# A change to a kernel

A Trainium2 kernel in Tile for eight cores. Each change is traced through the code before it is run; then its result is given, and at the end why.

## The inputs

From the reference program:

~~~python
D_MODEL = 1024
BATCH = 1
SEQ = 256
DEPTH = 2
CHUNK = 64
PLE_DIM = 256
EPS = 1e-6
N_EVEN = (DEPTH + 1) // 2
N_ODD = DEPTH // 2
MIX_WIDTH = D_MODEL
A_HEADS = 8
A_HEAD_DIM = MIX_WIDTH // 2 // A_HEADS
A_WIDTH = A_HEADS * A_HEAD_DIM
GMLP_BLOCK = 128
B_WIDTH = MIX_WIDTH - A_WIDTH
CONV_W = 3
AB_IN = 2 * A_WIDTH + 3 * B_WIDTH
C_HEAD_DIM = 128
C_HEADS = D_MODEL // C_HEAD_DIM
C_WIDTH = C_HEADS * C_HEAD_DIM
D_FF = ((8 * D_MODEL // 3 + 127) // 128) * 128
N_EXPERTS = 8
TOP_K = 2
E_FF = 7 * D_MODEL // 2
kernel_name = "hybrid_gmlp_shortconv_hgrn2_moe_trunk"
_drawn_inputs = setup_float32
def setup_float32(seed: int = 0) -> dict:
    key = jax.random.key(0)
    ks = iter(jax.random.split(key, 32))
    f32 = jnp.float32
    def nrm(shape, scale):
        return jax.random.normal(next(ks), shape, f32) * scale
    return {
        "x": nrm((BATCH, SEQ, D_MODEL), 1.0),
        "p": nrm((DEPTH, BATCH, SEQ, PLE_DIM), 1.0),
        "norm_g": 1.0 + nrm((DEPTH, 4, D_MODEL), 0.1),
        "w_in_ab": nrm((N_EVEN, D_MODEL, AB_IN), D_MODEL ** -0.5),
        "a_ln_g": 1.0 + nrm((N_EVEN, A_WIDTH), 0.1),
        "a_ln_b": nrm((N_EVEN, A_WIDTH), 0.1),
        "a_ws": nrm((N_EVEN, A_HEADS, GMLP_BLOCK, GMLP_BLOCK), GMLP_BLOCK ** -0.5),
        "a_bs": 1.0 + nrm((N_EVEN, A_HEADS, GMLP_BLOCK), 0.1),
        "b_conv": nrm((N_EVEN, CONV_W, B_WIDTH), CONV_W ** -0.5),
        "w_out_ab": nrm((N_EVEN, MIX_WIDTH, D_MODEL), MIX_WIDTH ** -0.5),
        "ffn_w_gu": nrm((N_EVEN, D_MODEL, 2 * D_FF), D_MODEL ** -0.5),
        "ffn_w_down": nrm((N_EVEN, D_FF, D_MODEL), D_FF ** -0.5),
        "w_in_c": nrm((N_ODD, D_MODEL, 4 * C_WIDTH), D_MODEL ** -0.5),
        "lb_param": nrm((DEPTH, C_WIDTH), 0.5),
        "c_onorm_g": 1.0 + nrm((N_ODD, C_WIDTH), 0.1),
        "w_out_c": nrm((N_ODD, C_WIDTH, D_MODEL), C_WIDTH ** -0.5),
        "w_router": nrm((N_ODD, D_MODEL, N_EXPERTS), D_MODEL ** -0.5),
        "b_router": nrm((N_ODD, N_EXPERTS), 0.01),
        "e_w_gu": nrm((N_ODD, N_EXPERTS, D_MODEL, 2 * E_FF), D_MODEL ** -0.5),
        "e_w_down": nrm((N_ODD, N_EXPERTS, E_FF, D_MODEL), E_FF ** -0.5),
        "ple_w_proj": nrm((DEPTH, PLE_DIM, D_MODEL), PLE_DIM ** -0.5),
        "ple_w_gate": nrm((DEPTH, D_MODEL, D_MODEL), D_MODEL ** -0.5),
    }
def setup_float32(seed=0):
    import zlib
    import numpy as np
    out = dict(_drawn_inputs(seed))
    spreads = {}
    factors = {}
    for name, (base, spread) in spreads.items():
        noise = np.random.default_rng([zlib.crc32(name.encode()), seed]).standard_normal(out[name].shape)
        drawn = base * np.exp(spread * noise) if base else spread * noise
        out[name] = __import__('jax').numpy.asarray(drawn.astype(out[name].dtype))
    for name, factor in factors.items():
        out[name] = (out[name] * factor).astype(out[name].dtype)
    return out
def setup_inputs():
    return {k: jnp.asarray(v).astype(jnp.bfloat16) for k, v in setup_float32(0).items()}
~~~

## The kernel

This version passes the check below. Lines that stand in the diff are not repeated here, as marked.

~~~python
import numpy as np
import ml_dtypes
from concourse import mybir
import concourse.bass as bass
BF = mybir.dt.bfloat16
F16 = mybir.dt.float16
F32 = mybir.dt.float32
ACT = mybir.ActivationFunctionType
ALU = mybir.AluOpType
EPS = 1e-6
SC = 1.0 / 32.0
CAP = 96
GROUPS = [list(range(8))]
LEVELS = [64, 32, 16, 8, 4, 2, 1]
def input_shard_spec():
    c8 = ("core_a", "core_b", "hbm")
    return {
        "e_w_gu": (None, c8, None, None),
        "e_w_down": (None, c8, None, None),
        "ffn_w_down": (None, c8, None),
    }
def _consts():
    ar = np.arange(128)
    cols = {}
    cols["ident"] = np.eye(128)
    cols["s1"] = (ar[:, None] == ar[None, :] - 1) * 1.0
    cols["s2"] = (ar[:, None] == ar[None, :] - 2) * 1.0
    cols["x1"] = (ar[:, None] == ar[None, :] + 127) * 1.0
    cols["x2"] = (ar[:, None] == ar[None, :] + 126) * 1.0
    ms = []
    for h in LEVELS:
        same = (ar[:, None] // (2 * h)) == (ar[None, :] // (2 * h))
        ms.append(same & ((ar[:, None] // h) % 2 == 0) & ((ar[None, :] // h) % 2 == 1))
    ms.append(ar[:, None] == ar[None, :])
    cols["mask"] = np.concatenate([m * 1.0 for m in ms], 1)
    cols["tri"] = (ar[:, None] <= ar[None, :]) * 1.0
    cols["ones"] = np.ones((128, 128))
    m32 = np.arange(32)
    for b in range(2):
        cols[f"f{b}"] = ((ar[:, None] % 16 == m32[None, :] % 16) & (m32[None, :] // 16 == b)) * 1.0
    cols["iota"] = np.tile(np.arange(256), (128, 1)) * 1.0
    off, o = {}, 0
    for k, v in cols.items():
        off[k] = (o, o + v.shape[1])
        o += v.shape[1]
    arr = np.concatenate(list(cols.values()), 1).astype(ml_dtypes.bfloat16)
    blk = ((ar[:, None] % 32) == (ar[None, :] % 32)).astype(np.float32)
    return arr, off, blk
def kernel(tc, ins, outs):
    nc = tc.nc
    pid = nc.sync.partition_id()
    out = outs[0]
    carr, coff, cblk = _consts()
    cten = nc.inline_tensor(carr, "consts_bf")
    bten = nc.inline_tensor(cblk, "consts_blk")
    V, S, T, G = nc.vector, nc.scalar, nc.tensor, nc.gpsimd
    from contextlib import ExitStack
    with ExitStack() as es:
        P = es.enter_context(tc.sbuf_pool(name="main", bufs=1))
        W = es.enter_context(tc.sbuf_pool(name="wts", bufs=1))
        PS = es.enter_context(tc.psum_pool(name="ps", bufs=8))
        def ps(shape, dt=F32, name="ps"):
            return PS.tile(shape, dt, name=name, tag="ps")
        cur = [P]
        def sb(shape, dt=F32, name=None, tag=None, bufs=1):
            return cur[0].tile(shape, dt, name=name, tag=tag or name, bufs=bufs)
        def sbm(shape, dt=F32, name=None, tag=None, bufs=1):
            return P.tile(shape, dt, name=name, tag=tag or name, bufs=bufs)
        phase = ExitStack()
        def next_phase(name):
# ... lines 71 to 77 stand in the diff
            if gate[0] is not None:
# ... lines 79 to 89 stand in the diff
        w_in, w_gu = w_ingu[:, :, 0:320], w_ingu[:, :, 320:1024]
        wab = ins["w_in_ab"][0].rearrange("(k p) n -> p k n", p=128)
        for j in range(5):
            ld(w_in[:, :, j * 64:(j + 1) * 64], wab[:, :, bass.ds(pid * 64 + j * 512, 64)])
        ws = sb([128, 128], BF, "ws")
        ld(ws[:], ins["a_ws"][0, bass.ds(pid, 1), :, :].rearrange("a i j -> (a i) j"))
        bs_b = sb([128, 1], BF, "bs_b")
        ld(bs_b[:], ins["a_bs"][0, bass.ds(pid, 1), :].rearrange("a (i o) -> (a i) o", o=1))
        lnr = sb([128, 5, 64], BF, "lnr")
# ... lines 99 to 131 stand in the diff
        def load_egu(g):
            egt[g] = w16(f"egu{g}", [128, 8, 2, 512])
            for u in range(2):
                for hk in range(2):
                    ld(egt[g][:, hk * 4:hk * 4 + 4, u, :], egu[:, hk * 4:hk * 4 + 4, u * 3584 + g * 512:u * 3584 + (g + 1) * 512])
        def load_edn(g):
            n = 8 if g < 3 else 4
# ... lines 139 to 183 stand in the diff
            return f"{s}_{cnt[0]}"
        mhalf = sbm([128, 2], F32, "mhalf")
        V.memset(mhalf[:], -0.5)
# ... lines 187 to 200 stand in the diff
            pt = ps([128, 2, 128], F16)
            for j in range(2):
                T.transpose(pt[:, j, :], src[:, j * 128:(j + 1) * 128], idh[:])
            o = sb([128, 256], F16, nm("spT"), "spT", 3)
            lastT[0] = V.tensor_copy(o[:], pt[:].rearrange("p a b -> p (a b)"))
            return o
        def sp_matmul(lhs_of_k, nk, w):
            pt = ps([128, 256])
            for k in range(nk):
                for q in range(4):
# ... lines 211 to 227 stand in the diff
            for b in range(2):
                for q in range(4):
# ... lines 230 to 238 stand in the diff
            th = sb([128, 256], F32, nm("th"), "th", 2)
            S.activation(out=th[:], in_=gp[:], func=ACT.Tanh, scale=0.5)
            t = sb([128, 256], F32, nm("t"), "tnorm", 2)
            V.scalar_tensor_tensor(out=t[:], in0=th[:], scalar=1.0, in1=pph[l][:], op0=ALU.add, op1=ALU.mult)
            o = sbm([128, 256], F32, name)
            V.tensor_tensor(out=o[:], in0=t[:], in1=x2[:], op=ALU.add)
            return o
        pt = ps([128, 64], BF)
        T.transpose(pt[:], ng_rows[:], C("ident")[0:64, 0:64])
        ngT = sb([128, 8], F32, "ngT")
        V.tensor_copy(ngT[:], pt[:, 0:8])
        ss0 = sb([128, 2], F32, "ss0")
        junk0 = sb([128, 1024], F32, "junk0")
        for b in range(2):
            S.activation(out=junk0[:], in_=x_tok[:, b, :], func=ACT.Square, scale=1.0 / 32.0, accum_out=ss0[:, b:b + 1])
        rs0 = sb([128, 2], F32, "rs0")
        rsq(rs0[:], ss0[:])
        xn = sb([128, 2, 1024], F16, "xn")
        V.tensor_scalar(out=xn[:, 0, :], in0=x_tok[:, 0, :], scalar1=rs0[:, 0:1], scalar2=None, op0=ALU.mult)
        S.activation(out=xn[:, 1, :], in_=x_tok[:, 1, :], func=ACT.Copy, scale=rs0[:, 1:2])
        xgT = sb([128, 8, 256], F16, "xgT")
        for half in range(2):
            pt = ps([128, 4, 256], F16)
            for k4 in range(4):
                k = half * 4 + k4
                for b in range(2):
                    T.transpose(pt[:, k4, b * 128:(b + 1) * 128], xn[:, b, k * 128:(k + 1) * 128], idh[:])
            V.tensor_tensor(out=xgT[:, half * 4:half * 4 + 4, :], in0=pt[:],
                            in1=ngT[:, half * 4:half * 4 + 4].unsqueeze(2).to_broadcast([128, 4, 256]), op=ALU.mult)
        pt = ps([128, 128], BF)
        T.transpose(pt[:], ws[:], C("ident"))
        wsT = sb([128, 128], F16, "wsT")
        V.tensor_scalar(out=wsT[:], in0=pt[:], scalar1=SC, scalar2=None, op0=ALU.mult)
        V.memset(wsT[64:128, 0:64], 0.0)
        bs_c = sb([128, 1], F32, "bs_c")
        V.tensor_scalar(out=bs_c[:], in0=bs_b[:], scalar1=SC, scalar2=None, op0=ALU.mult)
        cw = sb([128, 3, 64], F32, "cw")
        V.tensor_scalar(out=cw[:], in0=lnr[:, 2:5, :], scalar1=SC, scalar2=None, op0=ALU.mult)
        uv = sb([128, 2, 128], F32, "uv")
        y0 = sb([128, 2, 128], F16, "y0")
        xbs = sb([128, 2, 64], F32, "xbs")
        sconv = sb([128, 2, 64], F32, "sconv")
        zs = []
        for b in range(2):
            z = ps([128, 320])
            for k in range(8):
                T.matmul(z[:], lhsT=xgT[:, k, b * 128:(b + 1) * 128], rhs=w_in[:, k, :], start=(k == 0), stop=(k == 7))
            zs.append(z)
            S.activation(out=uv[:, b, :], in_=z[:, 0:128], func=ACT.Gelu_apprx_tanh)
            S.copy(xbs[:, b, :], z[:, 128:192])
            V.tensor_tensor(out=sconv[:, b, :], in0=z[:, 192:256], in1=xbs[:, b, :], op=ALU.mult)
        pc = sb([128, 3, 2, 64], F16, "pc")
        for k in range(3):
            V.tensor_tensor(out=pc[:, k], in0=sconv[:], in1=cw[:, k, :].unsqueeze(1).to_broadcast([128, 2, 64]), op=ALU.mult)
        cv = ps([128, 2, 64])
        T.matmul(cv[:], lhsT=C("ident"), rhs=pc[:, 2], start=True, stop=False)
        T.matmul(cv[:], lhsT=C("s1"), rhs=pc[:, 1], start=False, stop=False)
        T.matmul(cv[:], lhsT=C("s2"), rhs=pc[:, 0], start=False, stop=False)
        T.matmul(cv[:, 1, :], lhsT=C("x1"), rhs=pc[:, 1, 0, :], start=False, stop=False)
        T.matmul(cv[:, 1, :], lhsT=C("x2"), rhs=pc[:, 0, 0, :], start=False, stop=True)
        cvs = sb([128, 2, 64], F32, "cvs")
        S.copy(cvs[:], cv[:])
        vn = sb([128, 2, 64], F32, "vn")
        vst = sb([128, 2, 6], F32, "vst")
        vmv = sb([128, 2, 2], F32, "vmv")
        for b in range(2):
            V.bn_stats(out=vst[:, b, :], in_=uv[:, b, 64:128])
            V.bn_aggr(out=vmv[:, b, :], in_=vst[:, b, :])
        vrs = sb([128, 2], F32, "vrs")
        rsq(vrs[:], vmv[:, :, 1])
        for b in range(2):
            V.tensor_scalar(out=vn[:, b, :], in0=uv[:, b, 64:128], scalar1=vmv[:, b, 0:1], scalar2=vrs[:, b:b + 1],
                            op0=ALU.subtract, op1=ALU.mult)
        vn2 = sb([128, 2, 64], F32, "vn2")
        V.tensor_tensor(out=vn2[:], in0=vn[:], in1=lnr[:, 0, :].unsqueeze(1).to_broadcast([128, 2, 64]), op=ALU.mult)
        vnb = sb([128, 2, 64], F16, "vnb")
        V.tensor_tensor(out=vnb[:], in0=vn2[:], in1=lnr[:, 1, :].unsqueeze(1).to_broadcast([128, 2, 64]), op=ALU.add)
        fp = ps([128, 2, 64])
        T.matmul(fp[:], lhsT=wsT[:], rhs=vnb[:], start=True, stop=True)
# ... lines 318 to 339 stand in the diff
        for mt in range(3):
            n = 128 if mt < 2 else 96
            gp = ps([128, 2, 256])
            for u in range(2):
                for k in range(8):
                    T.matmul(gp[:n, u, :], lhsT=w_gu[:, k, u * 352 + mt * 128:u * 352 + mt * 128 + n], rhs=mov(hg1, k),
                             start=(k == 0), stop=(k == 7))
            sl = sb([128, 256], F32, nm("sl"), "sl", 2)
            S.activation(out=sl[:n], in_=gp[:n, 0, :], func=ACT.Silu)
            nat = "c (s b p) -> c b s p"
            for b in range(2):
# ... lines 351 to 377 stand in the diff
            for hh in range(2):
                pt = ps([128, 512])
                for mt in range(3):
                    n = 128 if mt < 2 else 96
                    T.matmul(pt[:], lhsT=hf[:n, mt, b * 128:(b + 1) * 128], rhs=w_dn[:n, mt, hh * 512:(hh + 1) * 512],
# ... lines 383 to 399 stand in the diff
        lb = sb([128, 1], F32, "lb")
        S.activation(out=lb[:], in_=lbd[:], func=ACT.Sigmoid)
        oml = sb([128, 1], F32, "oml")
        V.tensor_scalar(out=oml[:], in0=lb[:], scalar1=-1.0, scalar2=1.0, op0=ALU.mult, op1=ALU.add)
        qf = ps([128, 2, 256])
        for j in (1, 0):
            for k in range(8):
                T.matmul(qf[:, j, :], lhsT=w_c[:, k, j, :], rhs=mov(hg2, k), start=(k == 0), stop=(k == 7))
        sg = sb([128, 256], F32, "sg")
        S.activation(out=sg[:], in_=qf[:, 1, :], func=ACT.Sigmoid)
        fgt = sb([128, 256], F32, "fgt")
        V.tensor_scalar(out=fgt[:], in0=sg[:], scalar1=oml[:], scalar2=lb[:], op0=ALU.mult, op1=ALU.add)
        kk = sb([128, 256], F32, "kk")
        V.tensor_scalar(out=kk[:], in0=fgt[:], scalar1=-1.0, scalar2=1.0, op0=ALU.mult, op1=ALU.add)
        sq = sb([128, 256], F32, "sq")
        S.activation(out=sq[:], in_=qf[:, 0, :], func=ACT.Sigmoid)
        qq = sb([128, 256], F32, "qq")
        V.tensor_tensor(out=qq[:], in0=sq[:], in1=qf[:, 0, :], op=ALU.mult)
        ig = []
        for b in range(2):
            pt = ps([128, 2, 128])
            for k in range(8):
                T.matmul(pt[:], lhsT=mov(hg2, k)[:, b * 128:(b + 1) * 128], rhs=w_c[:, k, 2:4, :], start=(k == 0), stop=(k == 7))
            ig.append(pt)
        ib = sb([128, 2, 128], F16, "ib")
        gs = sb([128, 2, 128], F32, "gs")
        gs2 = sb([128, 2, 128], F32, "gs2")
        for b in range(2):
            S.activation(out=gs[:, b, :], in_=ig[b][:, 1, :], func=ACT.Sigmoid)
            V.tensor_copy(ib[:, b, :], ig[b][:, 0, :])
            V.scalar_tensor_tensor(out=gs2[:, b, :], in0=gs[:, b, :], scalar=SC, in1=ig[b][:, 1, :], op0=ALU.mult, op1=ALU.mult)
        G.tensor_tensor(out=gs2[:], in0=gs2[:], in1=ong[:].unsqueeze(1).to_broadcast([128, 2, 128]), op=ALU.mult)
        fcl = sb([128, 256], F32, "fcl")
        V.tensor_scalar(out=fcl[:], in0=fgt[:], scalar1=5.5e-20, scalar2=None, op0=ALU.max)
        lf = sb([128, 256], F32, "lf")
        S.activation(out=lf[:], in_=fcl[:], func=ACT.Ln)
        onef = sb([128, 256], F32, "onef")
        G.memset(onef[:], 1.0)
        bc = sb([128, 256], F32, "bc")
        V.tensor_tensor_scan(out=bc[:], data0=onef[:], data1=lf[:], initial=0.0, op0=ALU.mult, op1=ALU.add)
        allv = [128] + LEVELS
        D = sb([128, 2, 8, 128], F32, "Dd")
        E = D
        QT = sb([128, 9, 256], F16, "QT")
        KT = sb([128, 9, 256], F16, "KT")
        G.memset(QT[:], 0.0)
        G.memset(KT[:], 0.0)
        S.copy(QT[:, 8, :], qq[:])
        S.copy(KT[:, 8, :], kk[:])
        for li, h in enumerate(allv):
            n = 128 // h
            bv = bc[:].rearrange("p (n t h) -> p n t h", t=2, h=h)
            ref = bv[:, :, 0, h - 1:h].to_broadcast([128, n, h])
            d0 = D[:, 0, li, :].rearrange("p (n h) -> p n h", h=h)
            d1 = D[:, 1, li, :].rearrange("p (n h) -> p n h", h=h)
            e = V
            e.tensor_tensor(out=d0, in0=ref, in1=bv[:, :, 0, :], op=ALU.subtract)
            e.tensor_tensor(out=d1, in0=bv[:, :, 1, :], in1=ref, op=ALU.subtract)
            if li % 2 == 1:
                S.activation(out=E[:, :, li - 1:li + 1, :], in_=D[:, :, li - 1:li + 1, :], func=ACT.Exp)
        for li, h in enumerate(allv):
            for t, (src, dst) in enumerate(((kk, KT), (qq, QT))):
                e = V if t == 0 or li % 2 == 0 else G
                e.tensor_tensor(out=dst[:, li, :].rearrange("p (n t h) -> p n t h", t=2, h=h)[:, :, t, :],
                                in0=src[:].rearrange("p (n t h) -> p n t h", t=2, h=h)[:, :, t, :],
                                in1=E[:, t, li, :].rearrange("p (n h) -> p n h", h=h), op=ALU.mult)
        ops_ = ps([128, 2, 128])
        Asb = []
        xa = ps([128, 128])
        T.matmul(xa[:], lhsT=KT[:, 0, 0:128], rhs=QT[:, 0, 128:256], start=True, stop=True)
        xab = sb([128, 128], F16, "xab")
        S.copy(xab[:], xa[:])
        mk = C("mask").rearrange("p (l t) -> p l t", l=8)
        for b in range(2):
            As = sb([128, 8, 128], F16, f"As{b}")
            for half in range(2):
                ap_ = ps([128, 4, 128])
                for l4 in range(4):
                    l = 1 + half * 4 + l4
                    T.matmul(ap_[:, l4, :], lhsT=KT[:, l, b * 128:(b + 1) * 128], rhs=QT[:, l, b * 128:(b + 1) * 128], start=True, stop=True)
                V.tensor_tensor(out=As[:, half * 4:half * 4 + 4, :], in0=ap_[:], in1=mk[:, half * 4:half * 4 + 4, :], op=ALU.mult)
            Asb.append(As)
        for b in range(2):
            if b == 1:
                T.matmul(ops_[:, 1, :], lhsT=xab[:], rhs=ib[:, 0, :], start=True, stop=False)
            for l in range(8):
                T.matmul(ops_[:, b, :], lhsT=Asb[b][:, l, :], rhs=ib[:, b, :], start=(l == 0 and b == 0), stop=(l == 7))
        oss = sb([128, 2], F32, "oss")
        ojunk = sb([128, 128], F32, "ojunk")
        for b in range(2):
            S.activation(out=ojunk[:], in_=ops_[:, b, :], func=ACT.Square, scale=128.0 ** -0.5, accum_out=oss[:, b:b + 1])
        ors = sb([128, 2], F32, "ors")
        rsq(ors[:], oss[:])
# ... lines 493 to 508 stand in the diff
            T.matmul(lg[:], lhsT=tv[:, k % 2, k // 2, :], rhs=w_r[:, k, :], start=(k == 0), stop=(k == 7))
        lgs = sb([32, 8], F32, "lgs")
        V.tensor_tensor(out=lgs[:], in0=lg[:], in1=b_r[:], op=ALU.add)
        mx = sb([32, 8], F32, "mx")
        V.max(out=mx[:], in_=lgs[:])
        mid = sb([32, 1], F32, "mid")
        V.tensor_scalar(out=mid[:], in0=mx[:, 0:1], scalar1=mx[:, 1:2], scalar2=-0.5, op0=ALU.add, op1=ALU.mult)
        tg = sb([32, 8], F32, "tg")
        S.activation(out=tg[:], in_=lgs[:], func=ACT.Tanh, bias=mid[:])
        sel = sb([32, 8], F32, "sel")
        V.tensor_scalar(out=sel[:], in0=lgs[:], scalar1=mx[:, 1:2], scalar2=0.5, op0=ALU.is_ge, op1=ALU.mult)
        gate8 = sb([32, 8], F32, "gate8")
        gate_i = V.scalar_tensor_tensor(out=gate8[:], in0=tg[:], scalar=1.0, in1=sel[:], op0=ALU.add, op1=ALU.mult)
        gate[0] = None
        xchg(gts[:], gate8[:], rearrange="R (b p) S -> S (R p) b", sizes=dict(b=2, p=16))
        msk = sb([128, 2], BF, "msk")
        V.tensor_scalar(out=msk[:], in0=gts[:], scalar1=0.0, scalar2=None, op0=ALU.is_gt)
        cum = ps([128, 2])
        T.matmul(cum[:], lhsT=C("tri"), rhs=msk[:], start=True, stop=False)
        T.matmul(cum[:, 1:2], lhsT=C("ones"), rhs=msk[:, 0:1], start=False, stop=True)
        slot = sb([128, 2], F32, "slot")
        V.tensor_tensor(out=slot[:], in0=cum[:], in1=msk[:], op=ALU.mult)
        V.tensor_scalar(out=slot[:], in0=slot[:], scalar1=-1.0, scalar2=None, op0=ALU.add)
        selb = sb([128, 2, CAP], F16, "selb")
        selg = sb([128, 2, CAP], F32, "selg")
        for b in range(2):
            V.tensor_scalar(out=selb[:, b, :], in0=C("iota")[:, 0:CAP], scalar1=slot[:, b:b + 1], scalar2=None, op0=ALU.is_equal)
        V.tensor_copy(selg[:], selb[:])
        gsl = ps([CAP, 1])
        for b in range(2):
            T.matmul(gsl[:], lhsT=selg[:, b, :], rhs=gts[:, b:b + 1], start=(b == 0), stop=(b == 1))
        gsls = sb([CAP, 1], F32, "gsls")
        V.tensor_copy(gsls[:], gsl[:])
        pt = ps([CAP, 2, 128], F16)
        for b in range(2):
            T.transpose(pt[:, b, :], selb[:, b, :], idh[:])
        selT = sb([CAP, 2, 128], F16, "selT")
        V.tensor_copy(selT[:], pt[:])
        xe = sb([128, 8, CAP], F16, "xe")
        for half in range(2):
            pt = ps([128, 4, CAP])
            for k4 in range(4):
                k = half * 4 + k4
                q, j = k // 2, k % 2
                for b in range(2):
# ... lines 554 to 565 stand in the diff
            gp = ps([128, 4, CAP])
            up = ps([128, 4, CAP])
            for i in range(4):
                for u, pp in ((0, gp), (1, up)):
                    for k in range(8):
                        T.matmul(pp[:, i, :], lhsT=wt[:, k, u, i * 128:(i + 1) * 128], rhs=xe[:, k, :], start=(k == 0), stop=(k == 7))
            sl = sb([128, 4, CAP], F32, nm("sle"), "sle", 2)
            S.activation(out=sl[:], in_=gp[:], func=ACT.Silu)
            V.scalar_tensor_tensor(out=he[:, g * 4:g * 4 + 4, :], in0=up[:], scalar=SC, in1=sl[:], op0=ALU.mult, op1=ALU.mult)
        yp = [ps([CAP, 512]) for _ in range(2)]
        for f in range(28):
            for hh in range(2):
                T.matmul(yp[hh][:], lhsT=he[:, f, :], rhs=edt[f // 8][:, f % 8, hh * 512:(hh + 1) * 512], start=(f == 0), stop=(f == 27))
        ye = sb([CAP, 1024], F16, "ye")
        V.tensor_scalar(out=ye[:, 0:512], in0=yp[0][:], scalar1=gsls[:], scalar2=None, op0=ALU.mult)
        S.activation(out=ye[:, 512:1024], in_=yp[1][:], func=ACT.Copy, scale=gsls[:])
        pss = []
        for b in range(2):
            row = []
            for hh in range(2):
                pt = ps([128, 512])
# ... lines 587 to 595 stand in the diff
        fv = fin[:].rearrange("p (q b) c -> p q b c", q=4)
# ... lines 597 to 601 stand in the diff
~~~

## The check

Each version is built for the chip and then run in the instruction-level simulator with its race detector on. The run must end, and the outputs must be finite and agree with the reference within bounds. A version can fail by a data race, a semaphore race, a deadlock, NaN or inf, wrong values, a read of memory that it has not written, or a refusal by the build. The simulator fills memory that was never written with NaN and refuses most reads of bytes that still belong to an earlier tile. Tile gives a tile its slot at its first write; tiles of one tag take their slots in the order in which the code first writes them, while other ready work may be reordered; a deadlock over slots is found when the kernel is built. The race detector takes semaphore waits and drains, with what follows from them, as order. Queue order serves between TensorE's matmuls and transposes, except in the row-tile case below; on another engine it does not order a compute instruction's write after an earlier compute instruction's read, whatever the distance. It also counts as data races, when nothing orders them, two engines on one PSUM bank and 32-partition quadrant, reads included; two matmuls from different row tiles of one tiling mode into one bank and quadrant; and two Pool instructions in which different Q7 cores both read or both write the same 16 partitions, the cores being counted from each operand's start partition. A wait on an engine's compute instruction covers its earlier compute instructions. Most reads of SBUF or PSUM bytes last written under another tensor's name are refused, padding included.

## Change 1, to the kernel above

~~~diff
--- before.py
+++ after.py
@@ -71,7 +71,7 @@
             phase.close()
             cur[0] = phase.enter_context(tc.sbuf_pool(name=name, bufs=1, reuse_waits="tile"))
         def w16(name, shape):
-            return W.tile(shape, BF, name=name, tag="w16", bufs=6)
+            return W.tile(shape, BF, name=name, tag="w16", bufs=7)
         gate = [None]
         def ld(out, in_, eng=None):
             d = (eng or nc.sync).dma_start(out=out, in_=in_)
@@ -79,11 +79,13 @@
                 tc.add_manual_dep(d.ins, gate[0].ins.name, mybir.DependencyInfo(mybir.DependencyClass.Sync, mybir.DependencyReason.DATA),
                                   reason="pace weight loads behind the exchange")
             return d
+        next_phase("ph0")
         x_tok = sb([128, 2, 1024], BF, "x_tok")
         for b in range(2):
             ld(x_tok[:, b, :], ins["x"][0, b * 128:(b + 1) * 128, :])
-        cst = sb([128, carr.shape[1]], BF, "cst")
-        ld(cst[:], cten[:, :])
+        cst = sbm([128, carr.shape[1]], BF, "cst")
+        csplit = coff["mask"][0]
+        ld(cst[:, 0:csplit], cten[:, 0:csplit])
         ng_rows = sb([64, 128], BF, "ng_rows")
         ld(ng_rows[:], ins["norm_g"].rearrange("l i (k c) -> (l i k) c", c=128))
         w_ingu = w16("w_ingu", [128, 8, 1024])
@@ -99,33 +101,39 @@
         ld(lnr[:, 0, :], ins["a_ln_g"][0, bass.ds(pid * 64, 64)].partition_broadcast(128))
         ld(lnr[:, 1, :], ins["a_ln_b"][0, bass.ds(pid * 64, 64)].partition_broadcast(128))
         ld(lnr[:, 2:5, :], ins["b_conv"][0, :, bass.ds(pid * 64, 64)].partition_broadcast(128))
-        w_o = w16("w_o", [128, 8, 1024])
-        ld(w_o[0:64], ins["w_out_ab"][0, 0:512].rearrange("(k p) n -> p k n", p=64))
-        ld(w_o[64:128], ins["w_out_ab"][0, 512:1024].rearrange("(k p) n -> p k n", p=64))
-        blk = sb([128, 128], F32, "blk")
+        ptok = sb([32, 2, 256], BF, "ptok")
+        ld(ptok[:], ins["p"][:, 0, bass.ds(pid * 32, 32), :].rearrange("l m c -> m l c"))
+        w_o = sb([128, 1024], BF, "w_o")
+        ld(w_o[0:64], ins["w_out_ab"][0, bass.ds(pid * 64, 64)])
+        ld(w_o[64:128], ins["w_out_ab"][0, bass.ds(pid * 64 + 512, 64)])
+        proj = w16("proj", [128, 2, 2, 1024])
+        ld(proj[:], ins["ple_w_proj"].rearrange("l (k p) n -> p l k n", p=128))
+        blk = sbm([128, 128], F32, "blk")
         ld(blk[:], bten[:, :])
+        fgu = ins["ffn_w_gu"][0].rearrange("(k p) n -> p k n", p=128)
+        ld(w_gu[:, :, 0:352], fgu[:, :, bass.ds(pid * 352, 352)])
+        gsp = sbm([128, 8, 256], BF, "gsp")
+        for q in range(4):
+            ld(gsp[q * 32:(q + 1) * 32], ins["norm_g"].rearrange("l i (q c) -> q (l i) c", q=4)[q].partition_broadcast(32))
         xs = sb([128, 256], BF, "xs")
         for q in range(4):
             ld(xs[q * 32:(q + 1) * 32, :], ins["x"][0, bass.ds(pid * 32, 32), q * 256:(q + 1) * 256])
-        gsp = sb([128, 8, 256], BF, "gsp")
-        for q in range(4):
-            ld(gsp[q * 32:(q + 1) * 32], ins["norm_g"].rearrange("l i (q c) -> q (l i) c", q=4)[q].partition_broadcast(32))
+        ld(w_gu[:, :, 352:704], fgu[:, :, bass.ds(pid * 352 + 2816, 352)])
         def C(k):
             a, b = coff[k]
             return cst[:, a:b]
-        idh = sb([128, 128], F16, "idh")
+        idh = sbm([128, 128], F16, "idh")
         V.tensor_copy(idh[:], C("ident"))
-        ptok = sb([32, 2, 256], BF, "ptok")
-        proj = sb([128, 2, 2, 1024], BF, "proj")
         w_dnc = w16("w_dnc", [128, 7168])
         w_dn = w_dnc[:, 0:3072].rearrange("p (k n) -> p k n", k=3)
         w_c = w_dnc[:, 3072:7168].rearrange("p (k j n) -> p k j n", k=8, j=4)
         w_pg0 = w16("w_pg0", [128, 8, 1024])
-        w_oc = w16("w_oc", [128, 8, 1024])
-        lbt = sb([128, 2], BF, "lbt")
-        ong = sb([128, 128], BF, "ong")
-        w_r = sb([128, 8, 8], BF, "w_r")
-        b_r = sb([32, 8], BF, "b_r")
+        w_pg1 = sbm([128, 8, 1024], BF, "w_pg1")
+        w_oc = sbm([128, 1024], BF, "w_oc")
+        lbt = sbm([128, 2], BF, "lbt")
+        ong = sbm([128, 128], BF, "ong")
+        w_r = sbm([128, 8, 8], BF, "w_r")
+        b_r = sbm([32, 8], BF, "b_r")
         egu = ins["e_w_gu"][0, 0].rearrange("(k p) n -> p k n", p=128)
         edn = ins["e_w_down"][0, 0].rearrange("(f p) n -> p f n", p=128)
         egt, edt = {}, {}
@@ -139,45 +147,40 @@
             edt[g] = w16(f"edn{g}", [128, n, 1024])
             for a in range(0, n, 4):
                 ld(edt[g][:, a:a + 4, :], edn[:, g * 8 + a:g * 8 + a + 4, :])
-        def loads_ffn():
-            fgu = ins["ffn_w_gu"][0].rearrange("(k p) n -> p k n", p=128)
-            ld(w_gu[:, :, 0:352], fgu[:, :, bass.ds(pid * 352, 352)])
-            ld(w_gu[:, :, 352:704], fgu[:, :, bass.ds(pid * 352 + 2816, 352)])
         def loads_dn():
             ld(w_dn[:, 0:2, :], ins["ffn_w_down"][0, 0:256].rearrange("(k p) n -> p k n", p=128))
             ld(w_dn[0:96, 2, :], ins["ffn_w_down"][0, 256:352])
-            ld(ptok[:], ins["p"][:, 0, bass.ds(pid * 32, 32), :].rearrange("l m c -> m l c"))
-            ld(proj[:], ins["ple_w_proj"].rearrange("l (k p) n -> p l k n", p=128))
-            ld(w_pg0[:], ins["ple_w_gate"][0].rearrange("(k p) n -> p k n", p=128))
+            ld(cst[:, csplit:], cten[:, csplit:])
+        def loads_pg(w, l):
+            for a in (0, 4):
+                ld(w[:, a:a + 4], ins["ple_w_gate"][l].rearrange("(k p) n -> p k n", p=128)[:, a:a + 4])
         def loads_c():
             wcv = ins["w_in_c"][0].rearrange("(k p) n -> p k n", p=128)
             for j in range(4):
                 ld(w_c[:, :, j, :], wcv[:, :, bass.ds(pid * 128 + j * 1024, 128)])
             ld(lbt[:], ins["lb_param"][:, bass.ds(pid * 128, 128)].rearrange("l c -> c l"))
             ld(ong[:], ins["c_onorm_g"][0, bass.ds(pid * 128, 128)].partition_broadcast(128))
-        def loads_oc():
-            ld(w_oc[:], ins["w_out_c"][0].rearrange("(k p) n -> p k n", p=128))
+            ld(w_oc[:], ins["w_out_c"][0, bass.ds(pid * 128, 128), :])
             ld(w_r[:], ins["w_router"][0].rearrange("(k p) e -> p k e", p=128))
             ld(b_r[:], ins["b_router"][0].partition_broadcast(32))
-        yg0 = sb([128, 8, 32], F16, "yg0")
-        hg1 = sb([128, 8, 8, 32], F16, "hg1")
-        rf0 = sb([128, 2, 1024], F16, "rf0")
-        hg2 = sb([128, 8, 8, 32], F16, "hg2")
-        yg1 = sb([128, 8, 32], F16, "yg1")
-        hg3 = sb([128, 8, 256], F16, "hg3")
-        gts = sb([128, 2], F32, "gts")
-        rf1 = sb([128, 2, 1024], F16, "rf1")
-        fin = sb([128, 8, 256], BF, "fin")
+        rfm = sbm([128, 2, 1024], F16, "rfm")
+        hg1 = sbm([128, 8, 8, 32], F16, "hg1")
+        rf0 = sbm([128, 2, 1024], F16, "rf0")
+        hg2 = hg1
+        rfn = rfm
+        hg3 = sbm([128, 8, 256], F16, "hg3")
+        gts = sbm([128, 2], F32, "gts")
+        rf1 = rf0
+        fin = sbm([128, 8, 256], BF, "fin")
         cc = es.enter_context(tc.collective(
             replica_groups=GROUPS, sems=9,
-            shared_outs=[t[:] for t in (yg0, hg1, rf0, hg2, yg1, hg3, gts, rf1, fin)]))
+            shared_outs=[t[:] for t in (rfm, hg1, rf0, hg3, gts, fin)]))
         nsem = [0]
         def xchg(dst, src, **kw):
             i = nsem[0]
             nsem[0] += 1
             inc = cc.remote_dma_broadcast_einops(dst, src, remote_sem=cc.sems[i], **kw)
             cc.wait_inc(cc.sems[i], inc, acquire=[dst])
-        next_phase("ph0")
         cnt = [0]
         def nm(s):
             cnt[0] += 1
@@ -187,14 +190,14 @@
         def rsq(o, i, eps=EPS):
             V.tensor_scalar(out=o, in0=i, scalar1=eps, scalar2=None, op0=ALU.add)
             G.tensor_tensor(out=o, in0=o, in1=mhalf[:, 0:o.shape[1]], op=ALU.pow)
-        def sp_rstd(src, eps=EPS):
+        def sp_rstd(src, e=0):
             junk = sb([128, 256], F32, nm("junk"), "junk", 2)
             ss = sb([128, 1], F32, nm("ss"), "ss", 2)
             S.activation(out=junk[:], in_=src, func=ACT.Square, scale=1.0 / 32.0, accum_out=ss[:])
             pt = ps([128, 1])
             T.matmul(pt[:], lhsT=blk[:], rhs=ss[:], start=True, stop=True)
             r = sb([128, 1], F32, nm("rstd"), "rstd", 3)
-            rsq(r[:], pt[:], eps)
+            rsq(r[:], pt[:], EPS * (SC * SC if e else 1.0))
             return r
         lastT = [None]
         def sp_transpose(src):
@@ -211,17 +214,23 @@
                     T.matmul(pt[q * 32:(q + 1) * 32, :], lhsT=lhs_of_k(k), rhs=w[:, k, q * 256:(q + 1) * 256],
                              start=(k == 0), stop=(k == nk - 1), tile_position=(0, 32 * q))
             return pt
-        def add_normed(y_ps, base, gidx, name):
-            r = sp_rstd(y_ps[:], EPS * SC * SC)
+        def add_normed(y_ps, base, gidx, name, half=False):
             t = sb([128, 256], F32, nm("t"), "tnorm", 2)
-            V.scalar_tensor_tensor(out=t[:], in0=y_ps[:], scalar=r[:], in1=gsp[:, gidx, :], op0=ALU.mult, op1=ALU.mult)
+            r = sp_rstd(y_ps[:], 1)
+            V.tensor_tensor(out=t[:], in0=y_ps[:], in1=gsp[:, gidx, :], op=ALU.mult)
+            hb = None
+            if half:
+                hb = sb([128, 256], F16, nm("xb"), "hn", 2)
+                V.scalar_tensor_tensor(out=hb[:], in0=t[:], scalar=r[:], in1=base, op0=ALU.mult, op1=ALU.add)
             o = sbm([128, 256], F32, name)
-            V.tensor_tensor(out=o[:], in0=t[:], in1=base, op=ALU.add)
-            return o
-        def normed(xv_, gidx, dt=F16):
+            V.scalar_tensor_tensor(out=o[:], in0=t[:], scalar=r[:], in1=base, op0=ALU.mult, op1=ALU.add)
+            return (o, hb) if half else o
+        def normed(xv_, gidx):
+            t = sb([128, 256], F32, nm("t"), "tnorm", 2)
             r = sp_rstd(xv_)
-            o = sb([128, 256], dt, nm("hn"), "hn" + ("f" if dt == F32 else ""), 2)
-            V.scalar_tensor_tensor(out=o[:], in0=xv_, scalar=r[:], in1=gsp[:, gidx, :], op0=ALU.mult, op1=ALU.mult)
+            V.tensor_tensor(out=t[:], in0=xv_, in1=gsp[:, gidx, :], op=ALU.mult)
+            o = sb([128, 256], F16, nm("hn"), "hn", 2)
+            V.tensor_scalar(out=o[:], in0=t[:], scalar1=r[:], scalar2=None, op0=ALU.mult)
             return o
         def fold(rf):
             pt = ps([128, 256])
@@ -230,9 +239,7 @@
                     T.matmul(pt[q * 32:(q + 1) * 32, :], lhsT=C(f"f{b}"), rhs=rf[:, b, q * 256:(q + 1) * 256],
                              start=(b == 0), stop=(b == 1), tile_position=(0, 32 * q))
             return pt
-        def ple(x2, l, wg, name):
-            xb = sb([128, 256], F16, nm("xb"), "hn", 2)
-            V.tensor_copy(xb[:], x2[:])
+        def ple(x2, xb, l, wg, name):
             xT = sp_transpose(xb)
             xTv = xT[:].rearrange("c (j q m) -> c j q m", j=2, q=4)
             gp = sp_matmul(lambda k: xTv[:, k % 2, k // 2, :], 8, wg)
@@ -318,22 +325,52 @@
         V.scalar_tensor_tensor(out=y0[:, :, 0:64], in0=fp[:], scalar=bs_c[:], in1=uv[:, :, 0:64], op0=ALU.add, op1=ALU.mult)
         for b in range(2):
             V.tensor_tensor(out=y0[:, b, 64:128], in0=zs[b][:, 256:320], in1=cvs[:, b, :], op=ALU.mult)
-        def send_y(y, dst):
+        def reduce_scatter(pss, dst):
+            part = sb([128, 2, 1024], F16, nm("part"), "part", 1)
+            for b in range(2):
+                for hh in range(2):
+                    o = part[:, b, hh * 512:(hh + 1) * 512]
+                    if hh == 0:
+                        V.tensor_copy(o, pss[b][hh][:])
+                    else:
+                        gate[0] = S.copy(o, pss[b][hh][:])
+            xchg(dst[:].rearrange("p b n -> p (b n)"), part[:].rearrange("p b n -> p (b n)"), rearrange="R (S p) n -> S (R p) n", sizes=dict(p=16))
+        def mix_out(y, w, dst):
             pt = ps([128, 2, 128], F16)
             for b in range(2):
                 T.transpose(pt[:, b, :], y[:, b, :], idh[:])
-            yT = sb([128, 8, 32], F16, nm("yT"), "yT", 2)
-            gate[0] = V.tensor_copy(yT[:].rearrange("c s m -> c (s m)"), pt[:].rearrange("c b t -> c (b t)"))
-            xchg(dst[:], yT[:], rearrange="R c S m -> S c R m")
-        send_y(y0, yg0)
-        loads_ffn()
-        mix0 = sp_matmul(lambda k: yg0[:, k, :], 8, w_o)
-        x1 = add_normed(mix0, xs[:], 1, "x1")
+            yT = sb([128, 2, 128], F16, nm("yT"), "yT", 2)
+            V.tensor_copy(yT[:].rearrange("c b (s p) -> c s b p", s=8), pt[:].rearrange("c a (s b p) -> c (a s) b p", b=2, p=16))
+            pss = []
+            for b in range(2):
+                row = []
+                for hh in range(2):
+                    pt = ps([128, 512])
+                    T.matmul(pt[:], lhsT=yT[:, b, :], rhs=w[:, hh * 512:(hh + 1) * 512], start=True, stop=True)
+                    row.append(pt)
+                pss.append(row)
+            reduce_scatter(pss, dst)
+        mix_out(y0, w_o, rfm)
+        loads_dn()
+        loads_pg(w_pg0, 0)
+        pph = []
+        for l in range(2):
+            pt = ps([128, 2, 32], BF)
+            for j in range(2):
+                T.transpose(pt[:, j, :], ptok[:, l, j * 128:(j + 1) * 128], C("ident")[0:32, 0:32])
+            pT = sb([128, 2, 32], BF, nm("pT"), "pT", 2)
+            V.tensor_copy(pT[:], pt[:])
+            pp = sp_matmul(lambda k: pT[:, k, :], 2, proj[:, l])
+            h = sbm([128, 256], F32, nm("pph"))
+            S.activation(out=h[:], in_=pp[:], func=ACT.Copy, scale=0.5)
+            pph.append(h)
+        x1 = add_normed(fold(rfm), xs[:], 1, "x1")
         hn = normed(x1[:], 2)
         hT = sp_transpose(hn)
         gate[0] = lastT[0]
         xchg(hg1[:], hT[:].rearrange("c (k m) -> c k m", k=8), repeat="R c k m -> S c k R m")
-        loads_dn()
+        loads_c()
+        load_egu(0)
         def mov(hg, k):
             return hg[:, (k % 2) * 4 + k // 2].rearrange("c r m -> c (r m)")
         hf = sb([128, 3, 256], F16, "hf")
@@ -351,27 +388,6 @@
                 V.scalar_tensor_tensor(out=hf[:n, mt, b * 128:(b + 1) * 128].rearrange("c (s p) -> c s p", s=8),
                                        in0=gp[:n, 1, :].rearrange(nat, b=2, s=8)[:, b], scalar=SC,
                                        in1=sl[:n].rearrange(nat, b=2, s=8)[:, b], op0=ALU.mult, op1=ALU.mult)
-        def reduce_scatter(pss, dst, tag):
-            part = sb([128, 2, 1024], F16, nm("part"), "part", 1)
-            for b in range(2):
-                for hh in range(2):
-                    o = part[:, b, hh * 512:(hh + 1) * 512]
-                    if hh == 0:
-                        gate[0] = V.tensor_copy(o, pss[b][hh][:])
-                    else:
-                        S.copy(o, pss[b][hh][:])
-            xchg(dst[:].rearrange("p b n -> p (b n)"), part[:].rearrange("p b n -> p (b n)"), rearrange="R (S p) n -> S (R p) n", sizes=dict(p=16))
-        pph = []
-        for l in range(2):
-            pt = ps([128, 2, 32], BF)
-            for j in range(2):
-                T.transpose(pt[:, j, :], ptok[:, l, j * 128:(j + 1) * 128], C("ident")[0:32, 0:32])
-            pT = sb([128, 2, 32], BF, nm("pT"), "pT", 2)
-            V.tensor_copy(pT[:], pt[:])
-            pp = sp_matmul(lambda k: pT[:, k, :], 2, proj[:, l])
-            h = sbm([128, 256], F32, nm("pph"))
-            V.tensor_scalar(out=h[:], in0=pp[:], scalar1=0.5, scalar2=None, op0=ALU.mult)
-            pph.append(h)
         pss = []
         for b in range(2):
             row = []
@@ -383,17 +399,17 @@
                              start=(mt == 0), stop=(mt == 2))
                 row.append(pt)
             pss.append(row)
-        reduce_scatter(pss, rf0, "a")
-        loads_c()
-        x2 = add_normed(fold(rf0), x1[:], 3, "x2")
-        x3 = ple(x2, 0, w_pg0, "x3")
+        reduce_scatter(pss, rf0)
+        load_egu(1)
+        load_egu(2)
+        x2, x2b = add_normed(fold(rf0), x1[:], 3, "x2", True)
+        x3 = ple(x2, x2b, 0, w_pg0, "x3")
         next_phase("ph1")
         hn = normed(x3[:], 4)
         hT = sp_transpose(hn)
         gate[0] = lastT[0]
-        loads_oc()
-        load_egu(0)
-        load_egu(1)
+        loads_pg(w_pg1, 1)
+        load_egu(3)
         xchg(hg2[:], hT[:].rearrange("c (k m) -> c k m", k=8), repeat="R c k m -> S c k R m")
         lbd = sb([128, 1], F32, "lbd")
         V.tensor_tensor(out=lbd[:], in0=lbt[:, 1:2], in1=lbt[:, 0:1], op=ALU.subtract)
@@ -493,16 +509,13 @@
         y1 = sb([128, 2, 128], F16, "y1")
         for b in range(2):
             V.scalar_tensor_tensor(out=y1[:, b, :], in0=ops_[:, b, :], scalar=ors[:, b:b + 1], in1=gs2[:, b, :], op0=ALU.mult, op1=ALU.mult)
-        send_y(y1, yg1)
-        load_egu(2)
-        mix1 = sp_matmul(lambda k: yg1[:, k, :], 8, w_oc)
-        x4 = add_normed(mix1, x3[:], 5, "x4")
+        mix_out(y1, w_oc, rfn)
+        load_egu(4)
+        x4 = add_normed(fold(rfn), x3[:], 5, "x4")
         next_phase("ph2")
         hi = normed(x4[:], 6)
         xchg(hg3[:], hi[:], repeat="R (a p) c -> S (R p) a c", sizes=dict(a=8, p=16))
         hiT = sp_transpose(hi)
-        gate[0] = lastT[0]
-        load_egu(3)
         lg = ps([32, 8])
         tv = hiT[:].rearrange("c (j q m) -> c j q m", j=2, q=4)
         for k in range(8):
@@ -554,12 +567,10 @@
                     T.matmul(pt[:, k4, :], lhsT=hg3[:, q * 2 + b, j * 128:(j + 1) * 128], rhs=selb[:, b, :], start=(b == 0), stop=(b == 1))
             V.tensor_copy(xe[:, half * 4:half * 4 + 4, :], pt[:])
         gate[0] = gate_i
-        for g in (4, 5, 6):
+        for g in (5, 6):
             load_egu(g)
         for g in range(4):
             load_edn(g)
-        w_pg1 = w16("w_pg1", [128, 8, 1024])
-        ld(w_pg1[:], ins["ple_w_gate"][1].rearrange("(k p) n -> p k n", p=128))
         he = sb([128, 28, CAP], F16, "he")
         for g in range(7):
             wt = egt[g]
@@ -587,9 +598,9 @@
                 T.matmul(pt[:], lhsT=selT[:, b, :], rhs=ye[:, hh * 512:(hh + 1) * 512], start=True, stop=True)
                 row.append(pt)
             pss.append(row)
-        reduce_scatter(pss, rf1, "b")
-        x5 = add_normed(fold(rf1), x4[:], 7, "x5")
-        x6 = ple(x5, 1, w_pg1, "x6")
+        reduce_scatter(pss, rf1)
+        x5, x5b = add_normed(fold(rf1), x4[:], 7, "x5", True)
+        x6 = ple(x5, x5b, 1, w_pg1, "x6")
         x6b = sb([128, 256], BF, "x6b")
         V.tensor_copy(x6b[:], x6[:])
         xchg(fin[:], x6b[:], repeat="R (a p) c -> S (R p) a c", sizes=dict(a=8, p=16))
@@ -597,5 +608,5 @@
         ov = out[0].rearrange("(s b p) (q c) -> b q s p c", b=2, q=4, s=8)
         for b in range(2):
             for q in range(4):
-                nc.sync.dma_start(out=ov[b, q], in_=fv[:, q, b, :])
+                (nc.sync, nc.scalar)[q % 2].dma_start(out=ov[b, q], in_=fv[:, q, b, :])
         phase.close()
~~~

### Trace

1. Hunks in order:
- `w16` has `bufs=7`.
- `next_phase("ph0")` moves up, so early `sb` tiles go to the phase pool.
- `cst` is loaded in two parts.
- `w_o` and `w_oc` become `[128, 1024]`, `proj` joins tag `w16`, and `w_pg1` becomes an `sbm` tile.
- The `w_gu` loads move up.
- Constants become `sbm`.
- `rfm` is new, with `hg2 = hg1`, `rfn = rfm`, `rf1 = rf0`.
- `sp_rstd`, `add_normed`, `normed` and `ple` are rewritten.
- `send_y` becomes `mix_out`, which multiplies locally and then reduce-scatters.
- `pph` is computed earlier, on ScalarE.
- Weight loads are reordered.
- Output DMAs alternate between two queues.

2. Does `mix_out` place tokens where `fold` expects them? `pt[:].rearrange("c a (s b p) -> c (a s) b p", b=2, p=16)` has s=4, so a·4+s is destination S and the token is S·32+b·16+p. Strides 128 and 32 merge, since 4·32=128. It is written to `yT[c, b, S*16+p]`. The first index is token 0 at (b0, column 0); a middle one, token 48, goes to (b1, column 16); the last, token 255, goes to (b1, column 127). The matmul puts (S p) on partitions, and `"R (S p) n -> S (R p) n"` sends 16 rows per core. `f{b}` sums partitions with k%16 = m%16 into rows m with m//16 = b. Row m is token pid·32+m, the order of `xs`.

3. Do the weight rows match? y0 columns 0:64 are this core's A channels and 64:128 its B channels. `w_o[0:64]` reads rows pid·64 and `w_o[64:128]` rows 512+pid·64. For y1, `w_out_c[0, bass.ds(pid * 128, 128), :]` is the core's head. Summing eight partial products replaces the gathered contraction, and the SC factor and `EPS * (SC * SC if e else 1.0)` stay together.

4. Is split `cst` read before it is written? `csplit` = 5·128 = 640 covers ident, s1, s2, x1 and x2, all that the first mixer uses. mask, tri, ones, f0, f1 and iota come with `ld(cst[:, csplit:], ...)` in `loads_dn()`, called before `fold(rfm)`. That load waits on `gate[0] = S.copy(...)` of `mix_out`, which needs no late column. There is no cycle.

5. Can a peer's second write into `hg1` hit a local read of the first value? The reads are the gate/up matmuls; `hf` needs them all; `part` needs `hf`; this core sends `part` into every peer's `rf0`. A peer sends `hg2` only after waiting for the `rf0` increments of all eight cores, then `x2`, `x3`, `hT`. So the earlier reads precede the overwrite through semaphores.
For `rfn`, a peer sends after receiving all `hg2` data, and this core's `hg2` follows `x3`, `x1` and the fold of `rfm`. For `rf1`, the peer needs `hg3` from here, which follows `x4`, `x3` and the fold of `rf0`. Each chain passes through every core.

6. Semaphores: the exchanges are rfm, hg1, rf0, hg2, rfn, hg3, gts, rf1, fin, using indices 0 to 8. `sems=9` suffices, and an aliased buffer has a fresh semaphore each time. `shared_outs` lists the six distinct tiles.

7. `w16` order: w_ingu, proj, w_dnc, w_pg0, egu0, egu1, egu2 fill seven slots. egu3, egu4, egu5 and egu6 take the slots of w_ingu, proj, w_dnc and w_pg0, all dead before the expert phase: w_gu after the FFN, proj after `pph`, w_c after the HGRN projections, w_pg0 after the first `ple`. edn0 to edn3 wait for egu0 to egu3, whose loads stand earlier. No load needed by egu0 stands behind edn0, so no cycle appears. `w_c` loads touch columns 3072:7168, apart from `w_dn`.

8. PSUM: each `ps` tile is at most 512 fp32, one bank. `mix_out` needs one transpose bank and four product banks, and the two copies release them. `zs` are released by the y0 writes before. In `add_normed` ScalarE's Square and VectorE's multiply both read `y_ps`; Tile serializes two engines on one bank within a tensor. Each multiply takes one PSUM tensor, within the one-PSUM-input limit of the Trainium skill's page "PSUM — Partial Sum Buffer". `pph` uses ScalarE, which may read PSUM.

9. Phase lifetime: after `next_phase("ph1")`, are ph0 tiles still read? x_tok, xs, lnr, w_o, ptok and hf are not. gsp, idh, blk, cst, w_oc, ong, lbt, w_r, b_r and pph are `sbm`. x2b is read only inside the first `ple`, before the phase ends; x5b lives and dies in ph2.

10. Space, in bytes per partition. W: 7·16384 = 114688. Main: cst 4480, blk 512, gsp 4096, idh 256, w_pg1 16384, w_oc 2048, small tiles about 512, five exchange buffers 20480, pph 2048, x1 to x6 6144; about 56960. Together about 171648. ph1: helper tags 6912, nine fp32 rows 9216, ib/gs/gs2 2560, D 8192, QT and KT 9216, As 4096, xab 256, small 576, y1 512, yT 1024, part 4096; about 46656. The total is about 218304, 213.2 KiB. ph0 sums to about 45376, total 217024.

11. Is that too much? The Trainium skill's page "SBUF — State Buffer" gives 224 KiB active (229376) and about 208 KiB (212992) once the 16 KiB software-descriptor scratch is reserved. The total is below the first and about 5 KiB above the second. Tags used once in ph1 though declared with 2 or 3 buffers (spT, yT, hn) could save about 2 KiB there, which does not settle it. No printed line issues an ordinary DMA from GpSimd; the queue of the remote broadcast and the reserve set for this build are not printed. Without the three aliases ph1 would reach 230592, above 224 KiB; with them it fits there. This stays open as the main risk.

12. Output: `(nc.sync, nc.scalar)[q % 2].dma_start` writes disjoint `ov[b, q]` blocks from `fin`, whose producer wait is `acquire=[dst]`. Both queues can issue plain copies. `gate[0]` points at earlier instructions wherever a gated load is issued, so pacing adds no backward edge.

13. Weighing: layout, semaphores, slots and phase lifetimes close. The riskiest new access is the second remote write into `hg1`, closed by the `rf0` wait in `reduce_scatter(pss, rf0)`. What could refuse it first is SBUF space at build, if 16 KiB is held back. The aliasing reads as fitted to the larger limit, so the forecast is a pass, with a build refusal as the alternative.

Verdict before the run: it passes the check (chance of passing: 62 in 100).

### Result

The version was refused by the build.

~~~text
ValueError: Not enough space for pool "ph0" with 44.3125 kb per partition, max_allocated=0 in MemoryType.SB. There was 40.21875 kb per partition left
Pool allocated at kernel.py:85
~~~

## Trying a fix

Steps 10 and 11 found this. Step 10's 45376 bytes for ph0 are the message's 44.3125 kb; 40.21875 kb, 41184 bytes, are left, so ph0 misses by 4192. Step 10's 46656 for ph1 would miss by 5472. A repair must free both phases.

~~~diff
--- before.py
+++ after.py
@@ -192,5 +192,5 @@
             G.tensor_tensor(out=o, in0=o, in1=mhalf[:, 0:o.shape[1]], op=ALU.pow)
         def sp_rstd(src, e=0):
-            junk = sb([128, 256], F32, nm("junk"), "junk", 2)
+            junk = sb([128, 256], F32, nm("junk"), "junk", 1)
             ss = sb([128, 1], F32, nm("ss"), "ss", 2)
             S.activation(out=junk[:], in_=src, func=ACT.Square, scale=1.0 / 32.0, accum_out=ss[:])
@@ -205,5 +205,5 @@
             for j in range(2):
                 T.transpose(pt[:, j, :], src[:, j * 128:(j + 1) * 128], idh[:])
-            o = sb([128, 256], F16, nm("spT"), "spT", 3)
+            o = sb([128, 256], F16, nm("spT"), "spT", 2)
             lastT[0] = V.tensor_copy(o[:], pt[:].rearrange("p a b -> p (a b)"))
             return o
@@ -223,5 +223,5 @@
                 hb = sb([128, 256], F16, nm("xb"), "hn", 2)
                 V.scalar_tensor_tensor(out=hb[:], in0=t[:], scalar=r[:], in1=base, op0=ALU.mult, op1=ALU.add)
-            o = sbm([128, 256], F32, name)
+            o = sbm([128, 256], F32, name, "xres", 2)
             V.scalar_tensor_tensor(out=o[:], in0=t[:], scalar=r[:], in1=base, op0=ALU.mult, op1=ALU.add)
             return (o, hb) if half else o
@@ -248,5 +248,5 @@
             t = sb([128, 256], F32, nm("t"), "tnorm", 2)
             V.scalar_tensor_tensor(out=t[:], in0=th[:], scalar=1.0, in1=pph[l][:], op0=ALU.add, op1=ALU.mult)
-            o = sbm([128, 256], F32, name)
+            o = sbm([128, 256], F32, name, "xres", 2)
             V.tensor_tensor(out=o[:], in0=t[:], in1=x2[:], op=ALU.add)
             return o
@@ -340,5 +340,5 @@
             for b in range(2):
                 T.transpose(pt[:, b, :], y[:, b, :], idh[:])
-            yT = sb([128, 2, 128], F16, nm("yT"), "yT", 2)
+            yT = sb([128, 2, 128], F16, nm("yT"), "yT", 1)
             V.tensor_copy(yT[:].rearrange("c b (s p) -> c s b p", s=8), pt[:].rearrange("c a (s b p) -> c (a s) b p", b=2, p=16))
             pss = []
~~~

Two slots for x1 to x6 free 4096 bytes; each residual is read only until the next is written. The smaller junk, spT and yT tags free 1024, 512 and 512 more in ph0 and ph1. The 6144 bytes exceed ph1's shortfall of 5472 by 672. Slot reuse follows the data chain, so a deadlock is unlikely. The main risk is a fault in the exchanges that the refusal hid. Chance of passing: 77 in 100.

The patched version passed the check.

The run confirms that the patched version fits and passes; it was not run on a chip. The patch cures the fault for the check. All aliases, seven weight slots and the early `w_pg1` load stay. It gives up spare slots: `x3` must wait for the readers of `x1`, and a new `junk` waits sooner for an older one. No phase writes more than two `spT` tiles or one `yT`, so those two trims add no wait within a phase. Only the four trims together were run. By the message's numbers "ph0" cannot fit without the residual trim, since the other three free 2048 of 4192 bytes. By step 10's count "ph1" also needs the `junk` trim and one of the `spT` and `yT` trims.

## Why change 1 failed

The rule is space per partition: every permanent pool plus the open phase, each tag at its declared `bufs`, must fit in what is left once the descriptor scratch is reserved. The Trainium skill's page "SBUF — State Buffer" gives that as about 208 KiB. Before the change `bufs=6` kept the weight pool 16384 bytes smaller, and `w_pg1` took a slot of `w16` instead of 16384 bytes in "main".

On a chip. The build refuses this version, so no program exists and nothing reaches a chip.

The trace in hindsight. Step 10's count for "ph0" is the message's to the byte. Its permanent total of 171648 and the 41184 left together make 212832, about 208 KiB. Step 11 set the total beside both 229376 and 212992 and left the choice open because no ordinary GpSimd DMA is printed. The skill page states the carve-out without that condition.

Step 13 then chose the larger limit from "The aliasing reads as fitted to the larger limit", a guess about intent. On step 10's own totals "ph0" already exceeds about 208 KiB by about 4 KiB, and "ph1" by about 5 KiB.

Step 11 was right that trimming `spT`, `yT` and `hn` could save about 2 KiB and would not settle it. The patched version trims `spT` and `yT`, but also needed bytes from elsewhere, which it took from `junk` and the residual tiles.

To carry over. When a change adds buffers or tiles, or moves a tile into a permanent pool, add up permanent pools plus each phase with every declared buffer, and compare with 208 KiB per partition rather than 224.
